# Earlier prefetch of the first cache pages during the input projection, with a scratch tile moved, and an earlier gate matmul for the last prompt tile in the expert stage

A Trainium2 kernel in raw Bass, reviewed for correctness before it was run.

## The reference

~~~python
import functools
import jax, jax.numpy as jnp
from jax import lax
import numpy as np
D_MODEL = 1024
BATCH = 1
SEQ = 1024
DEPTH = 1
DEC_BATCH = 8
DEC_SEQ = 4
PAST_LEN = 4096
PAGE_SIZE = 128
N_HEADS = 8
HEAD_DIM = 64
ATT_WIDTH = N_HEADS * HEAD_DIM
Q_BLOCK = 128
CONV_CH = D_MODEL // 2
CONV_WIDTH = 31
PEER_HEADS = 8
N_KEYS = 128
N_EXPERTS = N_KEYS * N_KEYS
PEER_KEY_DIM = 256
HALF_KEY = PEER_KEY_DIM // 2
TOPK = 16
PEER_BLOCK = 128
PLE_DIM = 256
RMS_EPS = 1e-6
LN_EPS = 1e-5
IN_SPLITS = (ATT_WIDTH, 2 * ATT_WIDTH, 3 * ATT_WIDTH, 3 * ATT_WIDTH + N_HEADS,
             3 * ATT_WIDTH + N_HEADS + CONV_CH, 3 * ATT_WIDTH + N_HEADS + 2 * CONV_CH,
             3 * ATT_WIDTH + N_HEADS + 2 * CONV_CH + D_MODEL)
IN_COLS = 3 * ATT_WIDTH + N_HEADS + 2 * CONV_CH + 2 * D_MODEL
kernel_name = 'fox_conformer_peer_hybrid_step'
F32 = jnp.float32
def rmsnorm(x, g):
    xf = x.astype(F32)
    y = xf * lax.rsqrt(jnp.mean(xf * xf, axis=-1, keepdims=True) + RMS_EPS)
    return (y * g.astype(F32)).astype(x.dtype)
def layernorm(x, g, b):
    xf = x.astype(F32)
    mu = jnp.mean(xf, axis=-1, keepdims=True)
    var = jnp.mean(jnp.square(xf - mu), axis=-1, keepdims=True)
    y = (xf - mu) * lax.rsqrt(var + LN_EPS)
    return (y * g.astype(F32) + b.astype(F32)).astype(x.dtype)
def in_projection(h, g_mix, w_in, b_f):
    u = rmsnorm(h, g_mix)
    z = u @ w_in
    q, k, v, fl, ca, cb, ga, gc = jnp.split(z, IN_SPLITS, axis=-1)
    lead = h.shape[:-1]
    q = q.reshape(*lead, N_HEADS, HEAD_DIM)
    k = k.reshape(*lead, N_HEADS, HEAD_DIM)
    v = v.reshape(*lead, N_HEADS, HEAD_DIM)
    logf = jax.nn.log_sigmoid(fl.astype(F32) + b_f.astype(F32))
    glu = ca * jax.nn.sigmoid(cb)
    return q, k, v, logf, glu, ga, gc
def fox_prompt(q, k, v, logf):
    B, S, H, Dh = q.shape
    scale = HEAD_DIM ** -0.5
    cum = jnp.cumsum(logf, axis=1)
    nb = S // Q_BLOCK
    qb = jnp.swapaxes(q.reshape(B, nb, Q_BLOCK, H, Dh), 0, 1)
    cqb = jnp.swapaxes(cum.reshape(B, nb, Q_BLOCK, H), 0, 1)
    qpos = jnp.arange(S, dtype=jnp.int32).reshape(nb, Q_BLOCK)
    kpos = jnp.arange(S, dtype=jnp.int32)
    cum_k = jnp.swapaxes(cum, 1, 2)
    def block(args):
        qi, ci, pi = args
        s = jnp.einsum('bqhd,bkhd->bhqk', qi, k).astype(F32) * scale
        s = s + jnp.swapaxes(ci, 1, 2)[..., None] - cum_k[:, :, None, :]
        s = jnp.where(kpos[None, None, None, :] <= pi[None, None, :, None], s, -jnp.inf)
        p = jax.nn.softmax(s, axis=-1).astype(v.dtype)
        return jnp.einsum('bhqk,bkhd->bqhd', p, v)
    o = lax.map(block, (qb, cqb, qpos))
    return jnp.swapaxes(o, 0, 1).reshape(B, S, H * Dh)
def fox_sample(q, k, v, logf, cache_k, cache_v, cache_lf, page_table):
    Bd, Sd, H, Dh = q.shape
    scale = HEAD_DIM ** -0.5
    L = page_table.shape[1] * cache_k.shape[1]
    kp = cache_k[page_table].reshape(Bd, L, H, Dh)
    vp = cache_v[page_table].reshape(Bd, L, H, Dh)
    lfp = cache_lf[page_table].reshape(Bd, L, H).astype(F32)
    excl = lax.cumsum(lfp, axis=1, reverse=True) - lfp
    cnew_t = jnp.swapaxes(jnp.cumsum(logf, axis=1), 1, 2)
    s_past = jnp.einsum('bqhd,bkhd->bhqk', q, kp).astype(F32) * scale
    s_past = s_past + jnp.swapaxes(excl, 1, 2)[:, :, None, :] + cnew_t[..., :, None]
    s_new = jnp.einsum('bqhd,bkhd->bhqk', q, k).astype(F32) * scale
    s_new = s_new + cnew_t[..., :, None] - cnew_t[..., None, :]
    causal = jnp.arange(Sd)[None, :] <= jnp.arange(Sd)[:, None]
    s_new = jnp.where(causal, s_new, -jnp.inf)
    p = jax.nn.softmax(jnp.concatenate([s_past, s_new], axis=-1), axis=-1).astype(v.dtype)
    o = (jnp.einsum('bhqk,bkhd->bqhd', p[..., :L], vp)
         + jnp.einsum('bhqk,bkhd->bqhd', p[..., L:], v))
    return o.reshape(Bd, Sd, H * Dh)
def conv_branch(glu_ext, w_dw, b_dw, ln_g, ln_b, w_conv_proj):
    y = lax.conv_general_dilated(
        glu_ext, w_dw[:, None, :].astype(glu_ext.dtype), window_strides=(1,), padding='VALID',
        dimension_numbers=('NWC', 'WIO', 'NWC'), feature_group_count=CONV_CH)
    y = jax.nn.silu(layernorm(y + b_dw, ln_g, ln_b))
    return y @ w_conv_proj
def peer(u, w_pq, sub_keys, exp_u, exp_v):
    lead = u.shape[:-1]
    x = u.reshape(-1, D_MODEL)
    T = x.shape[0]
    nb = -(-T // PEER_BLOCK)
    x = jnp.pad(x, ((0, nb * PEER_BLOCK - T), (0, 0))).reshape(nb, PEER_BLOCK, D_MODEL)
    def block(xb):
        q = (xb @ w_pq).reshape(PEER_BLOCK, PEER_HEADS, 2, HALF_KEY)
        s = jnp.einsum('thpd,pnd->thpn', q, sub_keys).astype(F32)
        sv, si = lax.top_k(s, TOPK)
        comb = (sv[:, :, 0, :, None] + sv[:, :, 1, None, :]).reshape(PEER_BLOCK, PEER_HEADS, TOPK * TOPK)
        cidx = (si[:, :, 0, :, None] * N_KEYS + si[:, :, 1, None, :]).reshape(PEER_BLOCK, PEER_HEADS, TOPK * TOPK)
        tv, ti = lax.top_k(comb, TOPK)
        eidx = jnp.take_along_axis(cidx, ti, axis=-1)
        g = jax.nn.softmax(tv, axis=-1)
        ue = exp_u[eidx]
        ve = exp_v[eidx]
        a = jax.nn.gelu(jnp.einsum('td,thkd->thk', xb, ue).astype(F32), approximate=False)
        return jnp.einsum('thk,thkd->td', (g * a).astype(ve.dtype), ve)
    y = lax.map(block, x)
    return y.reshape(-1, D_MODEL)[:T].reshape(*lead, D_MODEL)
def layer(h, p_i, conv_prev, attend, g_mix, w_in, b_f, w_dw, b_dw, ln_g, ln_b, w_conv_proj,
          w_att_proj, w_out, g_ffn, w_pq, sub_keys, exp_u, exp_v, g_ple, w_ple, w_ple_gate):
    q, k, v, logf, glu, ga, gc = in_projection(h, g_mix, w_in, b_f)
    att = attend(q, k, v, logf) @ w_att_proj
    glu_ext = jnp.concatenate([conv_prev.astype(glu.dtype), glu], axis=1)
    conv = conv_branch(glu_ext, w_dw, b_dw, ln_g, ln_b, w_conv_proj)
    merged = jax.nn.sigmoid(ga) * att + jax.nn.sigmoid(gc) * conv
    h = h + merged @ w_out
    h = h + peer(rmsnorm(h, g_ffn), w_pq, sub_keys, exp_u, exp_v)
    h = h + (p_i @ w_ple) * jax.nn.sigmoid(rmsnorm(h, g_ple) @ w_ple_gate)
    return h, k, v, logf, glu_ext[:, -(CONV_WIDTH - 1):]
def setup_inputs(seed: int = 0) -> dict:
    key = jax.random.key(seed)
    ks = jax.random.split(key, 32)
    n_pages = PAST_LEN // PAGE_SIZE
    n_pool = (DEC_BATCH * n_pages * 5 + 3) // 4
    nrm = lambda k, shape, s=1.0: jax.random.normal(k, shape, F32) * s
    page_table = jax.random.permutation(ks[0], n_pool)[:DEC_BATCH * n_pages].reshape(DEC_BATCH, n_pages).astype(jnp.int32)
    return {
        'x_prompt': nrm(ks[1], (BATCH, SEQ, D_MODEL)),
        'x_sample': nrm(ks[2], (DEC_BATCH, DEC_SEQ, D_MODEL)),
        'cache_k': nrm(ks[3], (DEPTH, n_pool, PAGE_SIZE, N_HEADS, HEAD_DIM)),
        'cache_v': nrm(ks[4], (DEPTH, n_pool, PAGE_SIZE, N_HEADS, HEAD_DIM)),
        'cache_lf': jax.nn.log_sigmoid(4.0 + nrm(ks[5], (DEPTH, n_pool, PAGE_SIZE, N_HEADS), 0.5)),
        'state_conv': nrm(ks[6], (DEPTH, DEC_BATCH, CONV_WIDTH - 1, CONV_CH)),
        'page_table': page_table,
        'p_prompt': nrm(ks[7], (DEPTH, BATCH, SEQ, PLE_DIM)),
        'p_sample': nrm(ks[8], (DEPTH, DEC_BATCH, DEC_SEQ, PLE_DIM)),
        'g_mix': 1.0 + nrm(ks[9], (DEPTH, D_MODEL), 0.05),
        'w_in': nrm(ks[10], (DEPTH, D_MODEL, IN_COLS), D_MODEL ** -0.5),
        'b_f': 4.0 + nrm(ks[11], (DEPTH, N_HEADS), 0.5),
        'w_dw': nrm(ks[12], (DEPTH, CONV_WIDTH, CONV_CH), CONV_WIDTH ** -0.5),
        'b_dw': nrm(ks[13], (DEPTH, CONV_CH), 0.02),
        'ln_g': 1.0 + nrm(ks[14], (DEPTH, CONV_CH), 0.05),
        'ln_b': nrm(ks[15], (DEPTH, CONV_CH), 0.02),
        'w_conv_proj': nrm(ks[16], (DEPTH, CONV_CH, D_MODEL), CONV_CH ** -0.5),
        'w_att_proj': nrm(ks[17], (DEPTH, ATT_WIDTH, D_MODEL), ATT_WIDTH ** -0.5),
        'w_out': nrm(ks[18], (DEPTH, D_MODEL, D_MODEL), D_MODEL ** -0.5),
        'g_ffn': 1.0 + nrm(ks[19], (DEPTH, D_MODEL), 0.05),
        'w_pq': nrm(ks[20], (DEPTH, D_MODEL, PEER_HEADS * PEER_KEY_DIM), D_MODEL ** -0.5),
        'sub_keys': nrm(ks[21], (DEPTH, 2, N_KEYS, HALF_KEY), HALF_KEY ** -0.5),
        'exp_u': nrm(ks[22], (DEPTH, N_EXPERTS, D_MODEL), D_MODEL ** -0.5),
        'exp_v': nrm(ks[23], (DEPTH, N_EXPERTS, D_MODEL), PEER_HEADS ** -0.5),
        'g_ple': 1.0 + nrm(ks[24], (DEPTH, D_MODEL), 0.05),
        'w_ple': nrm(ks[25], (DEPTH, PLE_DIM, D_MODEL), PLE_DIM ** -0.5),
        'w_ple_gate': nrm(ks[26], (DEPTH, D_MODEL, D_MODEL), D_MODEL ** -0.5),
        'g_final': 1.0 + nrm(ks[27], (D_MODEL,), 0.05),
    }
def reference(x_prompt, x_sample, cache_k, cache_v, cache_lf, state_conv, page_table,
              p_prompt, p_sample, g_mix, w_in, b_f, w_dw, b_dw, ln_g, ln_b, w_conv_proj,
              w_att_proj, w_out, g_ffn, w_pq, sub_keys, exp_u, exp_v, g_ple, w_ple,
              w_ple_gate, g_final):
    hp, hs = x_prompt, x_sample
    kps, vps, lfps, cps = [], [], [], []
    kss, vss, lfss, css = [], [], [], []
    for i in range(DEPTH):
        lw = (g_mix[i], w_in[i], b_f[i], w_dw[i], b_dw[i], ln_g[i], ln_b[i], w_conv_proj[i],
              w_att_proj[i], w_out[i], g_ffn[i], w_pq[i], sub_keys[i], exp_u[i], exp_v[i],
              g_ple[i], w_ple[i], w_ple_gate[i])
        conv0 = jnp.zeros((hp.shape[0], CONV_WIDTH - 1, CONV_CH), hp.dtype)
        hp, kp, vp, lfp, cp = layer(hp, p_prompt[i], conv0, fox_prompt, *lw)
        kps.append(kp); vps.append(vp); lfps.append(lfp); cps.append(cp)
        att_s = functools.partial(fox_sample, cache_k=cache_k[i], cache_v=cache_v[i],
                                  cache_lf=cache_lf[i], page_table=page_table)
        hs, ks_, vs_, lfs_, cs_ = layer(hs, p_sample[i], state_conv[i], att_s, *lw)
        kss.append(ks_); vss.append(vs_); lfss.append(lfs_); css.append(cs_)
    y_prompt = rmsnorm(hp, g_final)
    y_sample = rmsnorm(hs, g_final)
    return (y_prompt, y_sample,
            jnp.stack(kps), jnp.stack(vps), jnp.stack(lfps), jnp.stack(cps),
            jnp.stack(kss), jnp.stack(vss), jnp.stack(lfss), jnp.stack(css))
_drawn_inputs = setup_inputs
def setup_inputs(seed=0):
    import zlib
    import numpy as np
    out = dict(_drawn_inputs(seed))
    spreads = {}
    factors = {'cache_lf': 6.241, 'b_dw': 2.8, 'ln_b': 3.871, 'g_ple': 6.429}
    for name, (base, spread) in spreads.items():
        noise = np.random.default_rng([zlib.crc32(name.encode()), seed]).standard_normal(out[name].shape)
        drawn = base * np.exp(spread * noise) if base else spread * noise
        out[name] = __import__('jax').numpy.asarray(drawn.astype(out[name].dtype))
    for name, factor in factors.items():
        out[name] = (out[name] * factor).astype(out[name].dtype)
    return out
~~~

## The kernel before

This version passed the check below.

Parts that the change does not touch are left out, as marked.

~~~python
import numpy as np
import concourse.bass as bass
from concourse import mybir
from contextlib import ExitStack
F32 = mybir.dt.float32
F32R = mybir.dt.float32r
I32 = mybir.dt.int32
U32 = mybir.dt.uint32
ACT = mybir.ActivationFunctionType
ALU = mybir.AluOpType
AX = mybir.AxisListType
ds = bass.ds
P = 128
D = 1024
KD = D // P
SEQ = 1024
NT = SEQ // P
BD, SD = 8, 4
NS = BD * SD
T = SEQ + NS
NCH = 3
CW = T // NCH
H, DH = 8, 64
AW = H * DH
AC = AW // P
HPC = P // DH
CC = 512
CK = CC // P
CWID = 31
PAD = CWID - 1
PAGE = 128
NPAGES = 32
PH, NK, TOPK = 8, 128, 16
SLOTS = PH * TOPK
PLE = 256
SCALE = DH ** -0.5
RMS_EPS, LN_EPS = 1e-6, 1e-5
NEG = -1e30
LOWEST = -3.0e38
QKV = 3 * AW
COL_CA = QKV + H
COL_CB = COL_CA + CC
COL_GA = COL_CB + CC
COL_GC = COL_GA + D
WS = 4
GRP = 4
NG = BD // GRP
QUAD = 4
NTURN = NPAGES // QUAD
V_MIX, V_PLE, V_BDW, V_LNG, V_LNB = 0, 8, 16, 20, 24
NVEC = 28
# ... lines 52 to 75 left out
class Scope:
# ... lines 77 to 80 left out
    def __exit__(self, *a):
        self.ctx.close()
        if self.sems and self.stage != 'all':
            for x in self.sems:
                self.nc.gpsimd.sem_clear(x)
            self.nc.all_engine_barrier()
    def sb(self, name, shape, dt=F32):
        t = self.ctx.enter_context(self.nc.sbuf_tensor(f"{self.stage}_{name}", shape, dt))
# ... lines 89 to 95 left out
    def ps(self, name, shape=(P, 512)):
        return self.ctx.enter_context(self.nc.psum_tensor(f"{self.stage}_ps_{name}", list(shape), F32))
    def sem(self, name):
        self.sems.append(self.ctx.enter_context(self.nc.semaphore(f"{self.stage}_{name}")))
# ... lines 100 to 212 left out
def project_inputs(nc, sh, io, uT, u_at, qkvT, qkvS, z, keep, vtok, gp, gs, pages, at):
    w = w_view(io["w_in"])
    start = [i * P for i in range(3 * AC)]
    for c in range(CK):
        start += [COL_CB + c * P, COL_CA + c * P]
    NQ, N = 3 * AC, len(start)
    HB = BD // 2
    ZAT = 3
    NROW = 9 + NG * SD
    with Scope(nc, "inproj") as s:
        ring = s.over("w", [P, WS, KD, P], F32, at["att"])
        whigh = s.over("w_high", [P, 2, KD, P], F32R, at["y"])
        wlow = s.over("w_low", [P, 2, KD, P], F32R, at["y"] + 8 * KD * P)
        tri = s.over("tri", [P, P], F32, at["att"] + 4 * WS * KD * P)
        lftok = s.over("lftok", [P, NT + 1, H], F32, at["y"] + 16 * KD * P)
        tot, later = (s.over(x, [P, NG, H], F32, at["y"] + 16 * KD * P + 4 * (NT + 1) * H + 4 * i * NG * H)
                      for i, x in enumerate(("totals", "later")))
        past = s.over("past", [BD * PAD // 2, 2, CC], F32, at["v"])
        a = s.over("a", [H, T], F32, at["gp"])
        lfp = s.over("lf_pages", [P, NG, PAGE * H], F32, at["att"])
        run = s.over("running", [P, NG, H, PAGE], F32, at["att"] + 4 * NG * PAGE * H)
        sh.qh = qh = s.over("qh", [DH + 2, 2, SEQ], F32, at["qkv"])
        sh.kh = kh = s.over("kh", [DH + 2, 2, SEQ], F32, at["qkv"] + 8 * SEQ)
        wf, wfh, wfl = s.sb("wf", [P, KD, H]), s.sb("wf_high", [P, KD, H], F32R), s.sb("wf_low", [P, KD, H], F32R)
        high, high_at = s.placed("x_high", [P, KD, T], F32R)
        tok, tokp = s.over("tok", [NS, CC], F32, high_at + 2048), s.over("tokp", [PAD, CC], F32, high_at + 2048 + 4 * CC)
        runs = s.over("runs", [P, CK * NS], F32, high_at + 16 * CC)
        low = s.over("x_low", [P, KD, T], F32R, u_at)
        cum, cum_at = s.placed("cum", [H, T])
        kst = s.over("k_rows", [P, 2, AW], F32, cum_at)
        sg = s.sb("sg", [P, T])
        banks = [[s.ps(f"b{q}{c}") for c in range(NCH)] for q in range(2)]
        pb = [s.ps("p0"), s.ps("p1")]
        lb, decay = pb[1][:, 0:(NT + 1) * H], pb[1][:, 0:NG * H]
        loaded = [s.sem(f"w_loaded{j}") for j in range(WS)]
        names = ("x_high x_split w_high w_split wf_loaded wf_high wf_split ready act_freed dve_freed z_turned z_made past_loaded "
                 "past_turned past_copied runs_made zeroed tok_turned tok_copied first_stored "
                 "k_turned v_turned k_copied v_copied lf_turned lf_copied z_step z_ready exp_ready ln_ready keep_made rows_stored "
                 "pt_loaded tri_step tri_made scan_step summed later_ready excl_ready later_copied sample_copied")
        e = {n: s.sem(n) for n in names.split()}
        block = s.block()
        got = sh.lf_gathered
        def by_act(x):
            return x % 2 == 0
        def freed_before(x):
            mine = [y for y in range(x - 1) if (y - x) % 2 == 0]
            return NCH * len(mine)
        def turned_at(x):
            return [t for t in range(NT + 1) if min(x - NQ, NT) == t or (x == N - 1 and t == NT)]
        @block.sync
        def _(sp):
            def load(x):
                if x >= WS:
                    sp.wait_ge(e["w_split"], x - WS + 1)
                sp.dma_start(ring[:, x % WS, :, :], w[:, :, start[x]:start[x] + P]).then_inc(loaded[x % WS], 16)
            def store_keys(t):
                sp.wait_ge(e["k_copied"], t + 1)
                dst = io["k_prompt"][0, 0, t * P:(t + 1) * P].rearrange("p h d -> p (h d)") if t < NT \
                    else io["k_sample"][0].rearrange("b s h d -> (b s) (h d)")
                sp.dma_start(dst, kst[0:P if t < NT else NS, t % 2, :]).then_inc(sh.k_stored[t % 2], 16)
            def store_decay_rows():
                sp.wait_ge(e["ln_ready"], 4)
# ... lines 275 to 295 left out
            sp.dma_start(past[:, :, :], io["state_conv"][0].rearrange("(a b) w c -> (b w) a c", a=2)).then_inc(e["past_loaded"], 16)
            sp.dma_start(wf[:, :, :], w[:, :, QKV:QKV + H]).then_inc(e["wf_loaded"], 16)
            sp.dma_start(io["conv_sample"][0, :, 0:PAD - SD], io["state_conv"][0, :, SD:PAD]).then_inc(e["first_stored"], 16)
            for g in range(NG):
                sp.dma_start(pages.row_page[:, g:g + 1], io["page_table"][GRP * g:GRP * g + GRP].rearrange("b (n a) -> (b n) a", a=1))\
                    .then_inc(e["pt_loaded"], 16)
            pages.load_table(sp)
            for x in range(WS, N):
                load(x)
                if x == 9:
                    store_decay_rows()
                if x == 11:
                    sp.wait_ge(e["lf_copied"], 1)
                    sp.dma_start(io["lf_prompt"][0, 0].rearrange("(t p) h -> p t h", p=P), lftok[:, 0:NT, :]).then_inc(e["first_stored"], 16)
                    sp.dma_start(io["lf_sample"][0].rearrange("b s h -> (b s) h"), lftok[0:NS, NT, :]).then_inc(e["first_stored"], 16)
                if x == 13:
                    store_head_rows()
                if x >= 16:
                    store_keys(x - 16)
            sp.wait_ge(e["rows_stored"], 16 * NROW)
            sp.wait_ge(e["sample_copied"], 1)
            for hd in range(2):
                sp.dma_start(qh[:, hd, :], sh.q_s[hd]).then_inc(sh.head_loaded[hd], 16)
                sp.dma_start(kh[:, hd, :], sh.k_s[hd]).then_inc(sh.head_loaded[hd], 16)
            for t in range(N - 16, NT + 1):
                store_keys(t)
            sp.wait_ge(e["v_copied"], NT + 1)
            sp.dma_start(io["v_sample"][0].rearrange("b s h d -> (b s) (h d)"), vtok[0:NS, NT, :]).then_inc(sh.v_stored, 16)
            for g in range(NG):
                sp.wait_ge(e["excl_ready"], H * (g + 1))
                sp.dma_start(sh.ex_s[g], run[:, g, :, :]).then_inc(sh.decay_stored, 16)
            sp.wait_ge(e["tok_copied"], 2)
            sp.dma_start(io["conv_sample"][0, :, PAD - SD:PAD], tok[:, :]).then_inc(sh.out_stored, 16)
            sp.dma_start(io["conv_prompt"][0, 0], tokp[:, :]).then_inc(sh.out_stored, 16)
            sp.dma_start(io["v_prompt"][0, 0].rearrange("(t p) h d -> p t (h d)", p=P), vtok[:, 0:NT, :]).then_inc(sh.out_stored, 16)
            sp.wait_ge(e["first_stored"], 48)
        @block.gpsimd
        def _(pool):
            pool.memset(keep[:, :], 1.0).then_inc(e["keep_made"], 1)
            pool.wait_ge(e["keep_made"], 1)
            pool.memset(keep[:, :].rearrange("h (b s) -> h b s", s=SD)[:, :, 0:1], 0.0).then_inc(e["keep_made"], 1)
            st = Steps(pool, e["tri_step"])
            st.link(pool.memset(tri[:, :], 1.0))
            st.link(pool.affine_select(out=tri[:, :], in_=tri[:, :], compare_op=ALU.is_ge, fill=0.0, base=0,
                                       pattern=[[-1, P]], channel_multiplier=1))
            t3 = tri[:, :].rearrange("p (b n) -> p b n", n=NPAGES)
            pool.affine_select(out=t3, in_=t3, compare_op=ALU.is_ge, fill=0.0, base=NPAGES - 1,
                               pattern=[[NPAGES, GRP], [0, NPAGES]], channel_multiplier=-1).then_inc(e["tri_made"], 1)
            for x in range(N):
                pool.wait_ge(loaded[x % WS], 16 * (x // WS) + 16)
                if x >= 2:
                    pool.wait_ge(e["ready"], NCH * (x - 1))
                pool.tensor_copy(whigh[:, x % 2, :, :], ring[:, x % WS, :, :]).then_inc(e["w_high"], 1)
                pool.wait_ge(e["w_high"], x + 1)
# ... lines 350 to 360 left out
            for g in range(NG):
                pool.indirect_dma_start(lfp[:, g, :], None, io["cache_lf"][0].rearrange("n k h -> n (k h)"),
                                        bass.IndirectOffsetOnAxis(pages.row_page[:, g:g + 1], 0)).then_inc(got[g], 16)
        @block.tensor
        def _(pe):
# ... lines 366 to 379 left out
            for x in range(N):
                for c in range(NCH):
# ... lines 382 to 385 left out
                    if x >= 2:
                        pe.wait_ge(e["act_freed"] if by_act(x) else e["dve_freed"], freed_before(x) - NCH + c + 1)
                    triple(banks[x % 2][c][:, 0:CW], c, whigh[:, x % 2, :, :], wlow[:, x % 2, :, :]).then_inc(e["ready"], 1)
                    if x == N - 1 and c == 0:
                        pe.wait_ge(e["tri_made"], 1)
                        pe.wait_ge(e["summed"], NG)
# ... lines 392 to 429 left out
            for c in range(CK):
                last = pe.transpose(pb[1][0:NS, c * P:(c + 1) * P], runs[:, c * NS:(c + 1) * NS], sh.ident[:, :])
            last.then_inc(e["tok_turned"], 1)
        @block.scalar
        def _(act):
            def take_key_rows(t):
# ... lines 436 to 439 left out
                if t >= 2:
                    act.wait_ge(sh.k_stored[t % 2], 16 * (t // 2))
                act.activation(kst[0:n, t % 2, :], pb[0][0:n, :], ACT.Copy).then_inc(e["k_copied"], 1)
            for c in range(NCH):
                act.activation(high[:, :, cols(c)], uT[:, :, cols(c)], ACT.Copy).then_inc(e["x_high"], 1)
            for x in range(N):
                if by_act(x):
                    for c in range(NCH):
                        act.wait_ge(e["ready"], NCH * x + c + 1)
                        if x < AC:
                            last = act.activation(qkvT[:, x, cols(c)], banks[0][c][:, 0:CW], ACT.Copy, scale=SCALE)
                        elif x < NQ:
                            last = act.activation(qkvT[:, x, cols(c)], banks[0][c][:, 0:CW], ACT.Copy)
                        else:
                            if x > NQ and c == 0:
                                act.wait_ge(e["dve_freed"], NCH * x // 2)
                            last = act.activation(sg[:, cols(c)], banks[0][c][:, 0:CW], ACT.Sigmoid)
# ... lines 457 to 465 left out
        def _(dve):
# ... lines 467 to 479 left out
            for x in range(N):
                if not by_act(x):
                    for c in range(NCH):
                        dve.wait_ge(e["ready"], NCH * x + c + 1)
                        bank = banks[1][c]
                        if x < AC:
                            dve.tensor_scalar(qkvT[:, x, cols(c)], bank[:, 0:CW], SCALE, None, ALU.mult).then_inc(e["dve_freed"], 1)
                            continue
                        if x < NQ:
                            dve.tensor_copy(qkvT[:, x, cols(c)], bank[:, 0:CW]).then_inc(e["dve_freed"], 1)
                            continue
                        if x == NQ + 1 and c == 0:
                            dve.wait_ge(e["zeroed"], 1)
                        dve.wait_ge(e["act_freed"], NCH * (x // 2) + c + 1)
# ... lines 494 to 548 left out
            for c in range(CK):
                last = dve.tensor_copy(runs[:, c * NS:(c + 1) * NS].rearrange("p (b s) -> p b s", s=SD), gs[:, c, :, PAD:PAD + SD])
            last.then_inc(e["runs_made"], 1)
            dve.wait_ge(e["later_copied"], 1)
# ... lines 553 to 558 left out
            dve.tensor_copy(tok[:, :], pb[1][0:NS, :]).then_inc(e["tok_copied"], 1)
PAGES_AT = 191 * 1024
class Pages:
    def __init__(self, nc, s, io):
        self.io = io
        self.table, self.row_page = s.sb("table", [1, 2, BD * NPAGES], I32), s.sb("page_of_row", [P, NG], I32)
        self.ring = s.over("pages", [P, 4, QUAD, AW], F32, PAGES_AT)
        self.table_loaded = s.sem("table_loaded")
        self.page_in = [s.sem(f"pages_loaded{r}") for r in range(4)]
        self.regs = None
    def load_table(self, sp):
        pt = self.io["page_table"]
        sp.dma_start(self.table[:, 0, :], pt.rearrange("(a b) n -> a (b n)", a=1)).then_inc(self.table_loaded, 16)
        for g in range(NG):
            for b in range(GRP):
                at = GRP * NPAGES * g + b
                sp.dma_start(self.table[:, 1, at:at + GRP * (NPAGES - 1) + 1:GRP], pt[GRP * g + b:GRP * g + b + 1, :],
                             allow_slow_non_contiguous=True).then_inc(self.table_loaded, 16)
    def load_quad(self, sp, r, row, at, cache):
        sp.load(self.regs, self.table[0:1, row, at:at + QUAD])
        for p in range(QUAD):
            page = sp.snap(self.regs[p], min_val=0, max_val=cache.shape[1] - 1)
            sp.dma_start(self.ring[:, r, p, :], cache[0, ds(page, 1)].rearrange("a k h d -> k (a h d)"))\
                .then_inc(self.page_in[r], 16)
    def load_first(self, sp, k_stored):
        self.regs = [sp.alloc_register(f"page{p}") for p in range(QUAD)]
        sp.wait_ge(self.table_loaded, 16 * (BD + 1))
        for q in range(4):
            if q == 3:
                sp.wait_ge(k_stored[0], 16 * (NT // 2 + 1))
                sp.wait_ge(k_stored[1], 16 * (NT // 2))
            self.load_quad(sp, q, 0, q * NPAGES, self.io["cache_k"])
def conv_taps(sh, done, gp, gs, yT):
    def tap(dve, w, channels=range(CK)):
        first = isinstance(w, int) and w == 0
        for c in channels:
            wc = sh.wdw[:, c:c + 1] if first else sh.wdw[:, ds(w * CK + c, 1)]
            yp = yT[:, c, 0:SEQ]
            ys = yT[:, c, SEQ:T].rearrange("p (b s) -> p b s", s=SD)
            for at, y, x in ((c, yp, gp[:, c, 0:SEQ] if first else gp[:, c, ds(w, SEQ)]),
                             (CK + c, ys, gs[:, c, :, 0:SD] if first else gs[:, c, :, ds(w, SD)])):
                if first:
                    bdw = sh.vec[:, V_BDW + c:V_BDW + c + 1]
                    ins = dve.tensor_scalar(y, x, wc, bdw, ALU.mult, ALU.add)
                else:
                    dve.wait_ge(done[at], w)
                    ins = dve.scalar_tensor_tensor(out=y, in0=x, scalar=wc, in1=y, op0=ALU.mult, op1=ALU.add)
                ins.then_inc(done[at], 1)
    return tap
def attention(nc, sh, io, qkvS, vtok, attT, taps, pages, qkv_at, tok_at):
    L = NPAGES * PAGE
    W4 = QUAD * PAGE
    NI = NPAGES // QUAD
    RK = DH + 2
    NUN = H * NT
    KSTEPS = GRP * NI
    STEPS = 2 * KSTEPS
    PV0 = KSTEPS // 2 + 3
    LEN = PV0 + KSTEPS // 2 + 1
    NSLOT = NG * LEN + 1
# ... lines 619 to 639 left out
    for j in range(NSLOT):
        for g in range(NG):
            if j == base[g] + PV0 - 1:
                t_uses[0].append(("new", g))
            if g and j == base[g]:
                t_uses[1].append(("out", g - 1))
            for i in range(NI):
                if j == base[g] + PV0 - 1 + 2 * i:
                    t_uses[i % 2].append(("prob", NI * g + i))
        for q in range(NG * STEPS):
            if slot_of[q] == j and q % STEPS < KSTEPS:
                for c in range(AC):
                    t_uses[c % 2].append(("key", AC * q + c))
    t_uses[1].append(("out", NG - 1))
    t_at = [{u: k for k, u in enumerate(x)} for x in t_uses]
    with Scope(nc, "att") as s:
# ... lines 656 to 664 left out
        lg = s.sb("logits", [P, L + SD])
        ring = pages.ring
        kT = s.sb("kT", [P, 2, AC, W4])
        qz = s.sb("qz", [P, AC, GRP, 32])
# ... lines 669 to 683 left out
        assert nc.sbuf_base <= min(PAGES_AT, tok_at)
        page_in = pages.page_in
        x_turned = [s.sem(f"x{i}_turned") for i in range(2)]
        x_copied = [s.sem(f"x{i}_copied") for i in range(2)]
        block = s.block()
        def keys_at(j):
            return [q for q in range(NG * STEPS) if slot_of[q] == j and q % STEPS < KSTEPS]
        def values_at(j):
            return [q for q in range(NG * STEPS) if slot_of[q] == j and q % STEPS >= KSTEPS]
        def split(q):
            g, x = q // STEPS, q % STEPS % KSTEPS
# ... lines 695 to 699 left out
        def _(sp):
            def load_head(hd):
                b = hd % 2
                if hd >= 2:
                    sp.wait_ge(e["scores_ready"], NT * (hd - 1))
                sp.dma_start(qh[:, b, :], sh.q_s[hd]).then_inc(loaded[b], 16)
                sp.dma_start(kh[:, b, :], sh.k_s[hd]).then_inc(loaded[b], 16)
            def load_step(q):
                g, i, x = split(q)
                r = stage_of(q)
                if q >= 4:
                    g4, x4 = (q - 4) // STEPS, (q - 4) % STEPS
                    if x4 < KSTEPS:
                        sp.wait_ge(x_turned[1], t_at[1][("key", AC * (q - 4) + 3)] + 1)
                    else:
                        sp.wait_ge(e["values_done"], KSTEPS * g4 + x4 - KSTEPS + 1)
                if q % STEPS < KSTEPS:
                    pages.load_quad(sp, r, 0, (GRP * g + x) * NPAGES + QUAD * i, io["cache_k"])
                else:
                    pages.load_quad(sp, r, 1, GRP * NPAGES * g + (QUAD * i + x) * GRP, io["cache_v"])
            def load_vnew(g):
                if g:
                    sp.wait_ge(e["new_weighed"], g)
                sp.dma_start(vnew[:, :, :], io["v_sample"][0, GRP * g:GRP * g + GRP].rearrange("b s h d -> s b (h d)"))\
                    .then_inc(e["vnew_loaded"], 16)
            pages.load_first(sp, sh.k_stored)
            for g in range(NG):
                sp.dma_start(cnew[:, g:g + 1], sh.cum_s[0, g].rearrange("h (x a) -> (h x) a", a=1)).then_inc(e["cnew_loaded"], 16)
            sp.wait_ge(sh.v_stored, 16)
            load_vnew(0)
            for j in range(NSLOT):
                for q in keys_at(j) + values_at(j):
                    if q + 4 < NG * STEPS:
                        load_step(q + 4)
                for hd in range(2, H):
                    if j == NT * (hd - 1) - 1:
                        load_head(hd)
                for g in range(1, NG):
                    if j == base[g]:
                        load_vnew(g)
            sp.wait_ge(sh.out_stored, 48)
        @block.gpsimd
        def _(pool):
            def load_bias(g):
                if g:
                    pool.wait_ge(e["pc_made"], NI * g)
                    pool.wait_ge(e["pn_made"], g)
                for b in range(GRP):
                    for q in range(SD):
                        row = GRP * q + b
                        pool.dma_start(lg[row::GRP * SD, 0:L].rearrange("h (n k) -> h n k", k=PAGE),
                                     sh.ex_s[g, b * NPAGES:(b + 1) * NPAGES].rearrange("n h k -> h n k")).then_inc(sh.bias_loaded, 16)
                        pool.dma_start(lg[row::GRP * SD, L:L + SD], sh.cum_s[1, g, :, SD * b:SD * b + SD]).then_inc(sh.bias_loaded, 16)
            pool.memset(qz[:, :, :, :], 0.0).then_inc(e["zeroed"], 1)
# ... lines 754 to 765 left out
        def _(pe):
# ... lines 767 to 811 left out
            def weigh_values(q):
                g, i, p = split(q)
                r = stage_of(q)
                if i == 0 and p == 0:
                    if g:
                        pe.wait_ge(e["osb_made"], g)
# ... lines 818 to 878 left out
            for j in range(NSLOT):
                keys, values = keys_at(j), values_at(j)
                for g in range(NG):
                    if j == base[g] + PV0 - 1:
                        turn_new(g)
                    if g and j == base[g]:
                        turn_out(g - 1)
                    for i in range(NI):
# ... lines 887 to 990 left out
        def _(dve):
# ... lines 992 to 1023 left out
            def scale(n):
# ... lines 1025 to 1027 left out
                dve.wait_ge(e["o_ready"], n + 1)
                if p >= 2 and n % (2 * NT) == 0:
                    dve.wait_ge(e["t_turned"], use_at[("att", 2 * (p - 2) + 1)] + 1)
                dve.tensor_scalar(att[:, p % 2, qb, half * DH:(half + 1) * DH], ob[:, (n % 2) * DH:(n % 2 + 1) * DH],
# ... lines 1032 to 1083 left out
            for j in range(NSLOT):
                for g in range(NG):
                    if j == base[g] + PV0 - 1:
                        copy_new(g)
                    if g and j == base[g]:
                        put_out(g - 1)
                    if j == base[g] + PV0 - 2:
# ... lines 1091 to 1096 left out
                for g in range(NG):
                    if j == base[g] + KSTEPS // 2:
                        add_new(g)
                    if g and j == base[g] - 1:
                        spread(g)
                if tap < CWID * CK:
# ... lines 1103 to 1113 left out
NA = 3
TA = NA * P
TB = T - TA
CB = TB // 2
class QueryWeights:
# ... lines 1119 to 1124 left out
    def load(self, sp, h):
        sp.dma_start(self.w[:, h % 3, :, :], w_view(self.io["w_pq"])[:, :, 2 * P * h:2 * P * h + 2 * P]).then_inc(self.loaded[h % 3], 16)
    def load_first(self, sp):
        sp.dma_start(self.sk[:, :, :], self.io["sub_keys"][0].rearrange("a n d -> n a d")).then_inc(self.sk_loaded, 16)
        for h in range(3):
            self.load(sp, h)
def first_tokens(nc, sh, io, attT, yT, u2A, queries):
# ... lines 1132 to 1134 left out
    with Scope(nc, "first") as s:
# ... lines 1136 to 1204 left out
        def _(pe):
            def gate(y):
                pe.wait_ge(e["w_split"], y + 1)
                if y >= 2:
# ... lines 1209 to 1307 left out
        def _(dve):
# ... lines 1309 to 1324 left out
            def invert_y(c):
                dve.wait_ge(e["var_ready"], c + 1)
                dve.tensor_scalar(rn[:, c, :], vb[c][:, 0:CW], 1.0 / CC, LN_EPS, ALU.mult, ALU.add).then_inc(e["var_taken"], 1)
                dve.wait_ge(e["var_taken"], c + 1)
                dve.reciprocal(rn[:, c, :], rn[:, c, :]).then_inc(e["inverted_y"], 1)
# ... lines 1330 to 1378 left out
REP = P // NS
def experts(nc, sh, io, attT, yT, mix_at, u2A, u2_at, queries):
    NU, NV = 8, 8
    LEAD = 2
    LAG = P + 8
    NC_ = 70
    blocks = [(0, 2, 16), (2, 8, 5), (8, 16, 1)]
    NUNIT = PH * NT + 2
    NTOK = P * NT + NS
# ... lines 1388 to 1406 left out
    TAIL = (1, 2, 3, 4, 5, 5, 6, 7, 8)
    def tail_step(t, x):
        if t == NT - 1:
            return tail_at(t) + (0, 0, 0, 1, 1, 1, 1, 1, 2)[x]
# ... lines 1411 to 1414 left out
    VX = TOPK * NUNIT - LAG
# ... lines 1416 to 1422 left out
    NTICK = v_end(NT) + 1
    LAST = tail_at(NT)
    NLATE = NT + 1 - NA
    NHALF = 4 * KD
    NKC = 2 * PH
    AHEAD = 6
    EARLY = [("q", 0), ("q", 1), ("s", 0), ("s", 1), ("q", 2)]
# ... lines 1430 to 1432 left out
    MIX, OUT, SCORE = 12, 47, 69
# ... lines 1434 to 1445 left out
    WLOAD = late_score_slot(NKC - 1) // 4
# ... lines 1447 to 1484 left out
    PK = PLE // P
    with Scope(nc, "exp") as s:
        V, V_at = s.placed("V", [P, NV, D])
        U = s.sb("U", [P, NU, D])
# ... lines 1489 to 1550 left out
        QS = NS // 4
# ... lines 1552 to 1568 left out
        def _(sp):
# ... lines 1570 to 1675 left out
            for n in range(LAST + 1):
# ... lines 1677 to 1704 left out
                for t in range(NT + 1):
                    if n == h_at(t):
                        load_h(t)
                    if n == p_at(t):
                        load_p(t)
                    if n == tail_step(t, FINISH):
                        store_tokens(t)
            sp.wait_ge(y_stored, tiles_in(NT))
        @block.gpsimd
        def _(pool):
# ... lines 1715 to 1747 left out
            for n in range(NTICK):
# ... lines 1749 to 1751 left out
                for k in range(TOPK):
# ... lines 1753 to 1757 left out
                    for x in range(1, NHALF, 2):
                        if k % 4 == 3 and mix_slot(x) + 4 == 4 * n + k // 4:
                            late_add(x)
        @block.tensor
        def _(pe):
# ... lines 1763 to 1787 left out
            def late_query(y):
                n, c = y // 2, y % 2
                h, a = n // 2, n % 2
                if n % 2 == 0 and c == 0:
                    pe.wait_ge(late_kw[h % 2], 16 * (h // 2 + 1))
                if y == 0:
# ... lines 1794 to 1808 left out
            def late_gate(x):
# ... lines 1810 to 1812 left out
                pe.wait_ge(late_w[i % 2], 64 * (i // 2 + 1))
                out = take("gate", x)
                for k in range(KD):
                    last = pe.matmul(out[:, 0:CB], zw[:, i % 2, 12 * r + k, :], uB[:, k, late_cols(c)], start=k == 0, stop=k == KD - 1)
# ... lines 1817 to 1883 left out
            def weigh(v):
# ... lines 1885 to 1889 left out
                if v == 0:
                    for b in (3, 4):
                        pe.wait_ge(bank_free[b], uses[b])
                if m == 0 and t >= 1:
                    pe.wait_ge(e["y_copied"], t)
                for f in range(2):
# ... lines 1896 to 1904 left out
            def turn_normed(t):
# ... lines 1906 to 1917 left out
                last.then_inc(e["u3_turned"], 1)
            def gate(t, f):
                pe.wait_ge(e["u3T_made"], t + 1)
                pe.wait_ge(e["pT_made"], t + 1)
# ... lines 1922 to 1925 left out
                half = slice(f * 512, (f + 1) * 512)
                for k in range(KD):
                    last = pe.matmul(wb[(0, 2)[f]][:, :], u3T[:, k, :], wg[:, k, half], start=k == 0, stop=k == KD - 1)
                last.then_inc(e["gate_ready"], 1)
                for k in range(PK):
                    last = pe.matmul(wb[(1, 0)[f]][:, :], pT[:, k, :], wp[:, k, half], start=k == 0, stop=k == PK - 1)
                last.then_inc(e["ple_ready"], 1)
            turn_sub_keys()
            for kind, n in EARLY:
                if kind == "q":
                    query(n)
                else:
                    score(n)
            for n in range(LAST + 1):
                for t in range(NT + 1):
                    if n == last_unit(t):
                        turn_indices(t)
                for k in range(TOPK):
                    v = TOPK * n + k - LAG
                    if 0 <= v < NTOK:
                        if v % P == 0:
                            turn_weights(v // P)
                        if v % 4 == 3:
                            weigh(v - 3)
                    if k % 4 == 3:
                        front(4 * n + k // 4)
                for t in range(NT + 1):
                    if n == tail_step(t, TURN):
                        turn_normed(t)
                    if n == tail_step(t, GATE0):
                        gate(t, 0)
                    if n == tail_step(t, GATE1):
                        gate(t, 1)
        @block.scalar
        def _(act):
            def take_query(n):
                made(act, "q", n)
                if n >= 2:
                    made(act, "s", n - 2)
                b = bank_of[("q", n)]
                act.activation(qA[:, n % 2, :], bank[b][:, 0:TA], ACT.Copy).then_inc(bank_free[b], 1)
            def take_scores(n):
                h, a = n // 2, n % 2
                made(act, "s", n)
                if h >= 2:
                    act.wait_ge(*first_stored(h - 2))
                b = bank_of[("s", n)]
                t0 = 1 if h < 3 else 0
                if t0:
                    act.activation(sc[:, h, a, :], bank[b][:, 0:P], ACT.Copy)
                act.activation(stA[:, h % 2, t0:NA, a * P:(a + 1) * P], bank[b][:, t0 * P:TA].rearrange("p (t n) -> p t n", n=P), ACT.Copy)\
                    .then_inc(bank_free[b], 1)
                if a:
                    evicted(act, "s", n - 1)
# ... lines 1980 to 1992 left out
            def take_late_scores(y):
# ... lines 1994 to 2004 left out
                last.then_inc(bank_free[b], 1)
                if a and f:
                    for x in (2 * n - 2, 2 * n - 1, 2 * n, 2 * n + 1):
                        evicted(act, "ls", x)
# ... lines 2009 to 2012 left out
            def late_sigmoid(x):
                made(act, "gate", x)
                if x >= 2:
                    evicted(act, "proj", x - 2)
                b = bank_of[("gate", x)]
                act.activation(sgB[:, x % 2, :], bank[b][:, 0:CB], ACT.Sigmoid).then_inc(bank_free[b], 1)
            def late_root(l):
# ... lines 2020 to 2126 left out
            for n in range(LAST + 1):
# ... lines 2128 to 2145 left out
                for t in range(NT + 1):
                    if n == tail_step(t, SUM):
                        root(t)
                    if n == tail_step(t, NORM):
                        normalize(t)
                    if n == tail_step(t, TURN):
                        take_turned(t)
                    if n == tail_step(t, GATE0):
                        open_gate(t, 0)
                    if n == tail_step(t, GATE1):
                        open_gate(t, 1)
                    if n == tail_step(t, ROOT2):
                        root_again(t)
        @block.vector
        def _(dve):
# ... lines 2161 to 2228 left out
            def late_weigh(x):
                i, c, r = x // 4, x // 2 % 2, x % 2
                evicted(dve, "gate", x)
                made(dve, "proj", x)
                b = bank_of[("proj", x)]
                m = mB[:, i, late_cols(c)]
                if x >= 4 and r:
                    dve.wait_ge(e["late_mixed"], x // 2 - 1)
                dve.tensor_tensor(tmpB[x // 2 % 2] if r else m, bank[b][:, 0:CB], sgB[:, x % 2, :], ALU.mult).then_inc(bank_free[b], 1)
# ... lines 2238 to 2328 left out
            for n in range(LAST + 1):
# ... lines 2330 to 2333 left out
                for t in range(NT + 1):
                    if n == last_unit(t):
                        take_indices(t)
                    if n == tail_step(t, SUM):
                        add_sums(t)
                    if n == tail_step(t, NORM):
                        invert(t)
                    if n == tail_step(t, PLE0):
                        add_ple(t, 0)
                    if n == tail_step(t, PLE1):
                        add_ple(t, 1)
                        square_again(t)
                    if n == tail_step(t, FINISH):
                        finish(t)
                if n < NUNIT:
                    dot(n)
def program(nc, io):
    with Scope(nc, "all") as s:
# ... lines 2352 to 2354 left out
        sh.q_s = nc.dram_tensor("q_rows", (H, DH + 2, SEQ), F32, kind="Internal").ap()
        sh.k_s = nc.dram_tensor("k_rows", (H, DH + 2, SEQ), F32, kind="Internal").ap()
        sh.cum_s = nc.dram_tensor("cum_rows", (2, NG, H, GRP * SD), F32, kind="Internal").ap()
        sh.ex_s = nc.dram_tensor("decay_rows", (NG, P, H, PAGE), F32, kind="Internal").ap()
        sh.u_f = nc.dram_tensor("normed_features", (P, KD, T), F32, kind="Internal").ap()
        sh.h_s = nc.dram_tensor("residual_rows", (NT + 1, P, D), F32, kind="Internal").ap()
        sh.x_s = nc.dram_tensor("normed_rows", (NT + 1, P, D), F32, kind="Internal").ap()
        sh.s_s = nc.dram_tensor("score_rows", (NT + 1, P, 2 * PH * P), F32, kind="Internal").ap()
        sh.bias_loaded = s.sem("bias_loaded")
        sh.k_stored = [s.sem(f"k_stored{b}") for b in range(2)]
        sh.head_loaded = [s.sem(f"head_loaded{b}") for b in range(2)]
        sh.v_stored, sh.out_stored, sh.decay_stored = (s.sem(x) for x in ("v_stored", "out_stored", "decay_stored"))
# ... lines 2367 to 2392 left out
_INS = ["x_prompt", "x_sample", "cache_k", "cache_v", "cache_lf", "state_conv", "page_table", "p_prompt", "p_sample",
        "g_mix", "w_in", "b_f", "w_dw", "b_dw", "ln_g", "ln_b", "w_conv_proj", "w_att_proj", "w_out", "g_ffn", "w_pq",
        "sub_keys", "exp_u", "exp_v", "g_ple", "w_ple", "w_ple_gate", "g_final"]
_OUTS = [("y_prompt", (1, SEQ, D)), ("y_sample", (BD, SD, D)), ("k_prompt", (1, 1, SEQ, H, DH)),
# ... lines 2397 to 2399 left out
def kernel(**inputs):
# ... lines 2401 to 2406 left out
    for name in _INS:
        a = _np.ascontiguousarray(inputs[name])
        arrays[f"in_{name}"] = a
        tensors[name] = nc.dram_tensor(f"in_{name}", a.shape, _mybir.dt.from_np(a.dtype), kind="ExternalInput").ap()
    for name, shape in _OUTS:
        tensors[name] = nc.dram_tensor(f"out_{name}", shape, _mybir.dt.float32, kind="ExternalOutput").ap()
# ... lines 2413 to 2416 left out
~~~

## The change

The first three quads of key-cache pages are now fetched at the end of the input projection, once the last projection matmul has released `x_high`, so attention starts with pages already arriving. The fourth quad shares memory with the key-row staging tile and stays in attention behind the `k_stored` waits. The small tile `runs` moves to the start of `x_high` to leave the page ring's range free. In the expert stage, the first gate half of the last prompt tile is issued halfway through its unit on the PE instead of at the unit's end.

~~~diff
--- before.py
+++ after.py
@@ -235,9 +235,9 @@
         sh.kh = kh = s.over("kh", [DH + 2, 2, SEQ], F32, at["qkv"] + 8 * SEQ)
         wf, wfh, wfl = s.sb("wf", [P, KD, H]), s.sb("wf_high", [P, KD, H], F32R), s.sb("wf_low", [P, KD, H], F32R)
         high, high_at = s.placed("x_high", [P, KD, T], F32R)
         tok, tokp = s.over("tok", [NS, CC], F32, high_at + 2048), s.over("tokp", [PAD, CC], F32, high_at + 2048 + 4 * CC)
-        runs = s.over("runs", [P, CK * NS], F32, high_at + 16 * CC)
+        runs = s.over("runs", [P, CK * NS], F32, high_at)
         low = s.over("x_low", [P, KD, T], F32R, u_at)
         cum, cum_at = s.placed("cum", [H, T])
         kst = s.over("k_rows", [P, 2, AW], F32, cum_at)
         sg = s.sb("sg", [P, T])
@@ -316,9 +316,13 @@
             sp.wait_ge(e["sample_copied"], 1)
             for hd in range(2):
                 sp.dma_start(qh[:, hd, :], sh.q_s[hd]).then_inc(sh.head_loaded[hd], 16)
                 sp.dma_start(kh[:, hd, :], sh.k_s[hd]).then_inc(sh.head_loaded[hd], 16)
-            for t in range(N - 16, NT + 1):
+            for t in range(N - 16, NT - 1):
+                store_keys(t)
+            sp.wait_ge(e["ready"], NCH * N)
+            pages.load_first(sp)
+            for t in range(NT - 1, NT + 1):
                 store_keys(t)
             sp.wait_ge(e["v_copied"], NT + 1)
             sp.dma_start(io["v_sample"][0].rearrange("b s h d -> (b s) (h d)"), vtok[0:NS, NT, :]).then_inc(sh.v_stored, 16)
             for g in range(NG):
@@ -579,15 +583,12 @@
         for p in range(QUAD):
             page = sp.snap(self.regs[p], min_val=0, max_val=cache.shape[1] - 1)
             sp.dma_start(self.ring[:, r, p, :], cache[0, ds(page, 1)].rearrange("a k h d -> k (a h d)"))\
                 .then_inc(self.page_in[r], 16)
-    def load_first(self, sp, k_stored):
+    def load_first(self, sp):
         self.regs = [sp.alloc_register(f"page{p}") for p in range(QUAD)]
         sp.wait_ge(self.table_loaded, 16 * (BD + 1))
-        for q in range(4):
-            if q == 3:
-                sp.wait_ge(k_stored[0], 16 * (NT // 2 + 1))
-                sp.wait_ge(k_stored[1], 16 * (NT // 2))
+        for q in range(3):
             self.load_quad(sp, q, 0, q * NPAGES, self.io["cache_k"])
 def conv_taps(sh, done, gp, gs, yT):
     def tap(dve, w, channels=range(CK)):
         first = isinstance(w, int) and w == 0
@@ -721,9 +722,11 @@
                 if g:
                     sp.wait_ge(e["new_weighed"], g)
                 sp.dma_start(vnew[:, :, :], io["v_sample"][0, GRP * g:GRP * g + GRP].rearrange("b s h d -> s b (h d)"))\
                     .then_inc(e["vnew_loaded"], 16)
-            pages.load_first(sp, sh.k_stored)
+            sp.wait_ge(sh.k_stored[0], 16 * (NT // 2 + 1))
+            sp.wait_ge(sh.k_stored[1], 16 * (NT // 2))
+            pages.load_quad(sp, 3, 0, 3 * NPAGES, io["cache_k"])
             for g in range(NG):
                 sp.dma_start(cnew[:, g:g + 1], sh.cum_s[0, g].rearrange("h (x a) -> (h x) a", a=1)).then_inc(e["cnew_loaded"], 16)
             sp.wait_ge(sh.v_stored, 16)
             load_vnew(0)
@@ -1946,14 +1949,16 @@
                         if v % P == 0:
                             turn_weights(v // P)
                         if v % 4 == 3:
                             weigh(v - 3)
+                    if n == tail_step(NT - 1, GATE0) and k == 7:
+                        gate(NT - 1, 0)
                     if k % 4 == 3:
                         front(4 * n + k // 4)
                 for t in range(NT + 1):
                     if n == tail_step(t, TURN):
                         turn_normed(t)
-                    if n == tail_step(t, GATE0):
+                    if n == tail_step(t, GATE0) and t != NT - 1:
                         gate(t, 0)
                     if n == tail_step(t, GATE1):
                         gate(t, 1)
         @block.scalar
~~~

## The check

The check is the build for the chip, then a run in the instruction-level simulator with its race detector on. The run must end, and the outputs must be finite and agree with the reference within bounds. The ways it can end:

A. it passes
B. a data race: two accesses to the same memory (SBUF, PSUM or DRAM) that nothing orders, a PSUM bank conflict among them
C. a semaphore race: a wait that different increments can meet, or an increment or clear that is not ordered with a wait and can change what the wait sees
D. deadlock or hang: instructions wait on each other for ever, whether the build finds the cycle, the simulator stops, or the run times out
E. NaN or inf turns up in an output or on the way
F. wrong values: finite, but they differ from the reference by more than the check allows
G. a read of memory that was never written or still holds another tile's data, or an access out of bounds
H. the build refuses the kernel: no space, an operand or instruction that the hardware rules do not allow, or a check of the builder such as low-precision accumulation
I. the chip stops the program with an error

## The review, before the run

**Page ring against the projection's buffers.** A ring slot is 4·512·4 = 8192 B, so slots 0–2 cover 191K–215K and slot 3 covers 215K–223K. `x_high` takes 33792 B, then `cum`/`kst`, then `sg`.

The old code loaded slots 0–2 at the start of attention with no wait for `k_stored` or `out_stored`, and it passed the race detector. So `kst`, `tok` and `tokp` likely do not lie in slots 0–2. The wait kept for quad 3 suggests that `kst` lies in slot 3. Slots 0–2 therefore likely fall inside `x_high`, and `sg`, still read by DVE at x = 19, lies above `kst`.

**Order on `x_high`.** SP waits `e["ready"]` ≥ NCH·N = 60. The PE increments it once per (x, c), and the consumers count the same way with `NCH * x + c + 1`. Value 60 is the last triple. ACT's write of `high` and the split that reads it come before the PE's reads. Safe.

**`runs`.** It is 4·32·4 = 512 B at `high_at`, and `tok` starts at +2048, so the two are disjoint. DVE writes it after its x loop, whose last trip (x = 19, odd) waited for `ready` = 60. The PE reads it before `tok_turned`, DVE's `tok_copied` follows, and SP waits for that before the scope ends. At the old offset +8192 it could reach into slot 0.

This place deserves the least trust. The literal 2048 in front of `tok` suggests that something else uses those bytes. If it is an attention overlay, the scope barrier covers it. If it is the last row of `vtok` (also 2048 B), the `v_sample` store would race with `runs`. No visible allocation in this scope claims the bytes.

**Deadlock in the projection.** SP now stores key rows 4, 5 and 6, waits for `ready` = 60, loads pages, then stores rows 7 and 8.
- ACT's `take_key_rows(7)` needs `k_stored[1]` ≥ 48, which is rows 1, 3 and 5.
- `take_key_rows(8)` needs `k_stored[0]` ≥ 64, which is rows 0, 2, 4 and 6.
- All of these are issued before the new wait, and all weight loads are issued earlier.
- The `summed` wait inside x = 19 hangs on the Pool gather and DVE, not on SP's later work.

No cycle.

**Semaphores.** `table_loaded` gets 1 + 8 DMAs, so 144 = 16·(BD+1) is exact. `page_in[r]` still gets 4·16 per quad in the same order. It belongs to `Pages`, already shared by both stages, so the projection's `sem_clear` does not touch it. Attention waits for 80 and 64 on `k_stored`, matching five even and four odd rows, before it loads quad 3.

**Registers.** `self.regs` is allocated in the earlier block and rewritten by `sp.load` before each `snap`, so no stale value crosses the block. The table outlives both stages.

**Expert gate.** `gate(NT - 1, 0)` runs exactly once: the later call excludes `t == NT - 1`, and k = 7 occurs once in unit GATE0. From the tuple `(0, 0, 0, 1, ...)`, and reading the hidden step names in the order they appear, TURN of tile 7 falls one unit before GATE0. `turn_normed(7)` then precedes the gate on the PE, and `u3T_made` ≥ 8 needs only work from the previous unit.

With LAG = 136, tile 7's last token (v = 1023) falls at n = 72, k = 7. `turn_weights(8)` comes at n = 72, k = 8, so it is not crossed. Only a few `weigh` calls of tile 8 swap places with the gate. `weigh` waits on banks 3 and 4, while the gate uses `wb`; the hidden bank waits keep their order. `gate(7, 1)` still follows.

**Numerics.** No arithmetic changes.

Chances: A 72%, B 15%, C 2%, D 5%, E 0.5%, F 2%, G 1.5%, H 1.5%, I 0.5%.

Forecast: A

## The result

The version passed the check. It also gave the right result on a Trainium2 chip.

## Why

**Pages loaded over `x_high`.** A quad is 4·512·4 = 8192 bytes, so slots 0–2 run from byte 195584 to 220160, and slot 3 runs to 228352. The old version loaded slots 0–2 in attention with no wait for the key stores, waited for them before slot 3, and passed. That suggests that `kst`, at `cum_at`, lies in slot 3.

If `kst` starts in slot 3 and the tiles from `x_high` (33792 bytes) through `cum` and `sg` (4224 each) are packed without gaps below 224 KiB, `high_at` lies between 186368 and 187136. Slots 0–2 then fall inside `x_high`. Its last readers are the matmul triples. `sp.wait_ge(e["ready"], NCH * N)` waits for 60, one increment for each of 20 trips and three chunks, each attached to the PE's own instruction.

The forget-gate products, also made from the inputs, must come earlier. SP waits for `ln_ready` in `store_decay_rows()` right after `load(9)`, before it issues any later weight load. A wait for 57 would have let the page DMAs write under the triples of x = 19 (not run).

**`runs`.** DVE writes it after its x loop, and no printed line orders that write against the page DMAs. As far as the printed lines show, it is the separate addresses that keep it safe. It now takes 512 bytes from `high_at`, below `tok` at +2048, and on the same packing it ends by 187648. At the old offset it would have ended between 195072 and 195840, either just short of slot 0 or up to 256 bytes inside it. Which of the two is not settled.

Attention's `assert nc.sbuf_base <= min(PAGES_AT, tok_at)` suggests why 2048 bytes were left in front of `tok`. Attention's own tiles may reach up to there, while the `tok` stores may still be in flight. `runs` is read by the PE before `tok_turned`, and SP waits for `tok_copied` before its last projection stores. It is therefore dead by the stage change. The value passed as `tok_at` is not printed.

**Quad 3 kept out of the early load.** In SP's code order the early load stands before `store_keys(7)` and `store_keys(8)`. Had the loop stayed `range(4)` with its `k_stored` waits, SP would have waited there for `k_stored[0]` ≥ 80. Rows 0, 2, 4 and 6 give only 64, and row 8's store would stand behind that wait on SP itself. That is a certain hang (not run). Without the waits, quad 3 would write over `kst` while rows are still staged. The new code loads it in attention behind both waits, 80 and 64, which match five even and four odd rows.

**The new wait in the projection.** Rows 4–6 are stored ahead of it. ACT's `take_key_rows(7)` needs rows 1, 3 and 5, and `take_key_rows(8)` needs rows 0, 2, 4 and 6. All are issued before SP stops, and so are all weight loads.

**Semaphores across the stages.** `page_in` is made from the same `s` as `table_loaded`. The old version already raised `table_loaded` in the projection and waited on it in attention, so that scope outlives both.

**The gate.** `gate(NT - 1, 0)` is issued once, because the later call now excludes that tile. The last token of tile 7, v = 1023, falls at n = 72, k = 7. If the tail begins at or after that unit and GATE0 has the offset 1 in `tail_step`, GATE0 is at least unit 73, and `turn_weights(8)` (n = 72, k = 8) is not crossed. The moved call then passes at most the `weigh` calls at k = 11 and 15 and the remaining `front` slots of its unit. The gate still waits for `u3T_made` and `pT_made`.

The evidence does not settle the step constants, the bank waits inside `gate`, or where `pT` is turned. Those lines are left out, and only the pass and the chip run cover them.

## On a chip

A simulator pass leaves open whether the page DMAs really stay behind the last matmul reads under the chip's timing. The order rests on the code's `ready` wait and on the Trainium skill's PSUM page, which says an update attached to an engine instruction fires on completion. The right result on the chip supports it for the run made.

## The review in hindsight

The forecast was right. Two steps decided it: counting `ready` to 60 with all readers of `x_high` behind that count, and listing which key rows are stored before SP stops against what `take_key_rows(7)` and `take_key_rows(8)` need.

One real gap remains. The review named the first 2048 bytes of `x_high` as the place deserving the least trust and offered two explanations, "an attention overlay" or "the last row of `vtok`", without choosing. The printed line `assert nc.sbuf_base <= min(PAGES_AT, tok_at)` favours the first: attention's tiles may extend to `tok_at`, so the use of those bytes beyond `x_high` itself would come after the stage change.

The addresses were also argued only by inference from the old pass. Adding up the printed tile sizes as well, with the packing assumed, would have bounded `high_at` and shown how close the old `runs` came to slot 0.

That TURN of tile 7 precedes GATE0 by a unit was read from the order of the names; the constants are left out.

## What to carry to other kernels

When a prefetch is moved into an earlier stage, list every tile of that stage that shares the prefetch's bytes, including small scratch overlays, and find for each a semaphore or a separate address. Then check that no wait carried along needs, directly or through another engine, work that stands behind it on the same queue. Here the fourth quad's waits would have needed such work, and the quad stayed in the later stage. Count the new wait against all increments of the last reader.
